# A change to a kernel

A Trainium2 kernel in Tile. Each change is traced through the code before it is run; then its result is given, and at the end why.

## The inputs

From the reference program:

~~~python
D_MODEL = 1024
BATCH = 1
SEQ = 512
DEPTH = 2
N_MEM = 256
RMS_EPS = 1e-6
N_SUBNORMS = 6
ML_HEADS = 4
ML_QK_DIM = D_MODEL // 2 // ML_HEADS
ML_V_DIM = D_MODEL // ML_HEADS
ML_CHUNK = 64
ML_GATE_CAP = 15.0
ML_IN_WIDTH = 2 * ML_HEADS * ML_QK_DIM + 2 * D_MODEL + 2 * ML_HEADS
SB_HEADS = 16
SB_HEAD_DIM = D_MODEL // SB_HEADS
SB_BLOCK = 128
XA_HEADS = 4
XA_HEAD_DIM = D_MODEL // XA_HEADS
D_FF = -(-8 * D_MODEL // (3 * 256)) * 256
N_ML_LAYERS = (DEPTH + 1) // 2
N_SB_LAYERS = DEPTH // 2
DEPTH_2 = 1
N_META = 16
HGRN_HEAD_V = 128
HGRN_WIDTH = D_MODEL // 2
HGRN_HEADS = HGRN_WIDTH // HGRN_HEAD_V
HGRN_EXPAND = 128
HGRN_KDIM = HGRN_HEADS * HGRN_EXPAND
CHUNK = 64
POOL_WINDOWS = (2, 4, 8, 16)
POOL_GROUPS = len(POOL_WINDOWS)
POOL_WIDTH = D_MODEL // 2
POOL_GROUP_DIM = POOL_WIDTH // POOL_GROUPS
D_FF_2 = 2816
CONV_WIDTH = 3
EPS = 1e-6
LOG_FLOOR = 1e-30
SPLITS = (HGRN_KDIM, HGRN_KDIM, HGRN_WIDTH, HGRN_WIDTH, POOL_WIDTH, D_MODEL, D_MODEL)
def setup_inputs(seed=0):
    out = dict(first_inputs(seed))
    for name, value in second_inputs(seed + 1).items():
        if name != "x":
            out[name + "_2"] = value
    return out
def setup_inputs(seed=0):
    import zlib
    import numpy as np
    out = dict(_drawn_inputs(seed))
    spreads = {}
    factors = {'ml_head_gain': 2.762,
     'meta_tokens_2': 2.862,
     'mix_norm_post_2': 3.044,
     'hgrn_out_norm_2': 5.481,
     'pool_scale_2': 4.024,
     'ffn_norm_post_2': 3.34,
     'ffn_conv_b_2': 8.0}
    for name, (base, spread) in spreads.items():
        noise = np.random.default_rng([zlib.crc32(name.encode()), seed]).standard_normal(out[name].shape)
        drawn = base * np.exp(spread * noise) if base else spread * noise
        out[name] = __import__('jax').numpy.asarray(drawn.astype(out[name].dtype))
    for name, factor in factors.items():
        out[name] = (out[name] * factor).astype(out[name].dtype)
    return out
~~~

## The kernel

This version passes the check below. Parts that the changes do not touch are left out, as marked.

~~~python
from collections import deque
from contextlib import ExitStack
import concourse.bass as bass
import concourse.tile as tile
from concourse import mybir
from concourse.masks import make_identity
from concourse._compat import with_exitstack
dt = mybir.dt
F32 = dt.float32
F32R = dt.float32r
BF16 = dt.bfloat16
U32 = dt.uint32
# ... lines 13 to 16 left out
P = 128
D = 1024
KC = D // P
S = 512
NM = 16
T = NM + S
EPS = 1e-6
FF = 2816
FC = FF // P
PH = ((0, 2), (2, 4), (4, 6), (6, 8), (8, 11))
HA = (16, 272)
HB = (272, 528)
SLOT = 1056
TABLES = {
# ... lines 31 to 40 left out
    def free(self):
        self.k.free_slots[self.cls].append(self.i)
class K:
    def __init__(self, ctx, tc, I, out, dbg=None):
        self.tc, self.nc, self.I, self.out = tc, tc.nc, I, out
        self.dbg_out = dbg or {}
        nc = self.nc
        self.V, self.A, self.G, self.E = nc.vector, nc.scalar, nc.gpsimd, nc.tensor
        self.cp = ctx.enter_context(tc.tile_pool(name="cp", bufs=1))
# ... lines 50 to 55 left out
        self.banks = {}
        self.xT = self.cp.tile([P, KC, T], F32, tag="xT", name="xT")
        self.HN = self.cp.tile([P, KC, 2, T], F32R, tag="HN", name="HN")
# ... lines 59 to 72 left out
    def S(self, dtype=F32, cls="A", name="s"):
        s = Slot(self, cls)
        s.i = self.free_slots[cls].popleft()
        s.t = self.sp.tile([P, SLOT], dtype, tag=s.i, name=self.nm(name))
        return s
    def set_banks(self, mm, at, o=0):
# ... lines 79 to 84 stand in the diff
        return self.pp.tile([P, 512], F32, tag=f"b{i}", name=self.nm("ps"))
    def tmp(self, tag, shape, dtype=F32, bufs=2):
        return self.np_.tile([P] + list(shape), dtype, tag=tag, name=self.nm(tag), bufs=bufs)
# ... lines 88 to 90 left out
    def act(self, out, in_, func, **kw):
        st = TABLES.get(func)
        if st is not None and st != self.table:
            p = self.A.preload_act_table_set(st).ins
            for i in self.table_users:
                self.after(p, i)
            self.table, self.table_load, self.table_users = st, p, []
        r = self.A.activation(out, in_, func, **kw)
        if st is not None:
            self.after(r.ins, self.table_load)
            self.table_users.append(r.ins)
        return r
    def after(self, ins, prev):
        self.tc.add_manual_dep(
            ins,
            prev.name,
            mybir.DependencyInfo(mybir.DependencyClass.NoSync, mybir.DependencyReason.DATA),
            reason="table order",
        )
    def mm3(self, ps, l, r, start, stop):
        (lh, ll), (rh, rl) = l, r
        mm = self.E.matmul
        mm(ps, lh, rh, start=start, stop=False)
        mm(ps, lh, rl, start=False, stop=False)
        mm(ps, ll, rh, start=False, stop=stop)
    def loadw(self, src, k0, nk, c0, ncol):
        raw = self.S(F32, "W", "wr")
        hi = self.S(F32R, "W", "wh")
# ... lines 119 to 126 left out
    def wpair(self, src, c0, ncol=256, kr=(0, KC), base=0):
        per = max(1, 1024 // ncol)
        nk = kr[1] - kr[0]
        parts = -(-nk // per)
        step = -(-nk // parts)
        ks, slots = [], []
        for k0 in range(kr[0], kr[1], step):
            a, b = self.loadw(src, k0, min(step, kr[1] - k0), c0, ncol)
            ks += a
            slots += b
        return [(h, l) for _, h, l in ks], slots
    def lin(self, w, j, act, rng, evac, ncol=P):
        ps = self.B()[:, : rng[1] - rng[0]]
        n = len(w)
        for k in range(n):
            h, l = w[k]
            c = slice(j * P, j * P + P)
            a = act(k)
            self.mm3(ps, (h[:, c], l[:, c]), (a[0][:, rng[0] : rng[1]], a[1][:, rng[0] : rng[1]]), k == 0, k == n - 1)
        evac(ps)
    def linN(self, w, act, t0, tn, evac):
        ncol = w[0][0].shape[-1]
        ps = self.B()[:tn, :ncol]
        n = len(w)
        for k in range(n):
            a = act(k)
            self.mm3(ps, (a[0][:, t0 : t0 + tn], a[1][:, t0 : t0 + tn]), w[k], k == 0, k == n - 1)
        evac(ps)
# ... lines 155 to 230 stand in the diff
        full = [(rngs[0][0], rngs[1][1])] if rngs[1][1] - rngs[0][0] <= 512 else rngs
        for p in range(nf):
            w, sl = ws(p * 256)
# ... lines 234 to 238 left out
        rest = [ws(p * 256) for p in range(nf, 4)]
        nxt = None
        for hi_, rng in enumerate(rngs):
            for p in range(nf, 4):
                w, sl = rest[p - nf]
                for j in range(2):
                    self.lin(w, j, act, rng, evac(2 * p + j, rng))
                if hi_ == 1:
                    for s in sl:
# ... lines 248 to 255 stand in the diff
    def consts(self):
        V, A, G, nc = self.V, self.A, self.G, self.nc
        c = lambda name, shape, d=F32: self.cp.tile(shape, d, tag=name, name=name)
        self.ident = c("ident", [P, P])
# ... lines 260 to 262 left out
        self.eps = c("eps", [P, 1])
        V.memset(self.eps, EPS)
        gn = c("gn", [P, 256])
        I = self.I
# ... lines 267 to 270 left out
        rows2 = [
            I[n].rearrange("l (c p) -> (l c) p", p=P)
            for n in ("ffn_norm_pre_2", "ffn_norm_post_2", "pool_scale_2", "hgrn_out_norm_2", "hgrn_lower_bounds_2")
        ]
# ... lines 275 to 281 stand in the diff
            for a in rr:
                nc.scalar.dma_start(st[r0 : r0 + a.shape[0]], a)
# ... lines 284 to 289 left out
        self.g_norm = lambda l, i: g((l * 6 + i) * 8)
        self.g_mem, self.g_head, self.g_mixpre, self.g_mixpost = g(96), g(104), g(112), g(120)
        self.g_fpre, self.g_fpost, self.g_pool, self.g_onorm, self.g_lb = g(128), g(136), g(144), g(148), g(152)
        self.g_cw = lambda w: g(156 + w * FC)
        self.g_cb = g(156 + 3 * FC)
    def load_x(self):
        I, nc = self.I, self.nc
        sl = []
        for ti in range(4):
# ... lines 299 to 312 stand in the diff
        raw = []
        for m in range(2):
# ... lines 315 to 317 left out
            ss = self.tmp("st1", [8], bufs=4)
# ... lines 319 to 329 left out
        for c in range(0, KC, 2):
            o = self.S(F32R, "A", "memT")
            ps = self.B("mm")
            for i in range(2):
                for m in range(2):
# ... lines 335 to 341 stand in the diff
        for s in raw:
            s.free()
        return out
    def kv_begin(self, layer):
        return self.memn(), self.wpair(self.I["xa_w_kv"][layer], 0)
    def kv(self, layer, begun=None):
        mt, w0 = begun or self.kv_begin(layer)
        W = self.I["xa_w_kv"][layer]
# ... lines 350 to 368 left out
    def xattn(self, layer, first):
        nc, V, A, E = self.nc, self.V, self.A, self.E
        kT, v = self.kvt
        W = self.I["xa_w_q"][layer]
        qs = {}
# ... lines 374 to 380 stand in the diff
            for h in range(nfst):
# ... lines 382 to 388 left out
        def att(h):
            qv = qs[h].t[:, :1024].rearrange("p (c t) -> p c t", c=2)
            pT = [self.B("at") for _ in range(2)]
            for tp in range(2):
# ... lines 393 to 403 left out
                        )
# ... lines 405 to 411 stand in the diff
                for i in range(2):
                    ti = tp * 2 + i
                    V.tensor_scalar_mul(e[:, i], e[:, i], st[:, 6 + i : 7 + i])
# ... lines 415 to 437 left out
                att(h - 1)
# ... lines 439 to 450 stand in the diff
                    actf(w, n, j, rng, *hid(n))
# ... lines 452 to 454 left out
        ys = [self.S(F32, "A", "y") for _ in range(4)]
        def down(ph):
            k0, k1 = 2 * PH[ph][0], 2 * PH[ph][1]
# ... lines 458 to 464 stand in the diff
                    for rng in one(down_rngs):
                        d = ys[p].t.rearrange("p (c t) -> p c t", c=2)[:, j, rng[0] : rng[1]]
                        if ph == 0:
                            self.lin(w, j, act, rng, lambda ps: self.A.copy(d, ps))
                        else:
# ... lines 470 to 484 stand in the diff
            if p == PH[done][1]:
                down(done)
                done += 1
# ... lines 488 to 499 stand in the diff
        self.lin(w[1][0], j, self.hn, rng, up)
    def mlstm(self):
        nc, V, A, E = self.nc, self.V, self.A, self.E
        I = self.I
        W = I["ml_w_in"][0]
# ... lines 505 to 508 left out
        wg = self.S(F32, "A", "wg")
# ... lines 510 to 513 left out
        bg = self.tmp("st1", [8], bufs=4)
# ... lines 515 to 521 left out
        ps = self.B("at")
        for rng in (HA, HB):
            o = ps[:64, rng[0] - NM : rng[1] - NM]
            for k in range(KC):
                a = self.hn(k)
                self.mm3(o, (wgsv[:, 0, k], wgsv[:, 1, k]), (a[0][:, rng[0] : rng[1]], a[1][:, rng[0] : rng[1]]), k == 0, k == KC - 1)
        wg.free()
        wgs.free()
# ... lines 530 to 536 stand in the diff
            rngs = ((NM, T),)
            wq, s1 = self.wpair(W, h * P, ncol=P)
            wk, s2 = self.wpair(W, 512 + h * P, ncol=P)
# ... lines 540 to 549 stand in the diff
        def att(h, qk, v, og):
            q, k = qk.t[:, :512], qk.t[:, 512:1024]
            sel = self.ident[0:4, h : h + 1].to_broadcast([4, P])
# ... lines 553 to 556 left out
            for si in range(4):
                n0 = si * P
# ... lines 559 to 565 stand in the diff
                    self.act(dd[:, P:w], Mb[:, n0 + P :], AF.Exp, scale=-1.0, bias=acol[:, si, h : h + 1])
                V.tensor_mul(Ps[si], dd[:, :w], sps[:, :w])
            den = self.B("at")
            for si in range(4):
                E.matmul(den[:, si * P :], self.ones, Ps[si], start=si == 0, stop=si == 3)
            eb = self.B("at")
            E.matmul(eb, sel, em, start=True, stop=True)
            num = [self.B("at") for _ in range(2)]
# ... lines 574 to 580 stand in the diff
            hv = qk.t[:, :1024].rearrange("p (c t) -> p c t", c=2)
            for c in range(2):
                V.tensor_mul(hv[:, c], da, num[c])
            sq = pt[0].t[:, :1024].rearrange("p (c t) -> p c t", c=2)
            self.act(sq, hv, AF.Square)
            for hf in range(2):
                ts_ = slice(hf * 256, hf * 256 + 256)
# ... lines 588 to 594 stand in the diff
                    V.scalar_tensor_tensor(hv[:, c, ts_], hv[:, c, ts_], self.g_head(n), r, op0=ALU.mult, op1=ALU.mult)
            ogv = og.t[:, :1024].rearrange("p (c t) -> p c t", c=2)
# ... lines 597 to 601 left out
        for h in range(4):
            og = self.S(F32, "A", "og")
# ... lines 604 to 610 stand in the diff
        self.act(tmp[32:36], th[32:36], AF.Abs)
        self.act(tmp[32:36], tmp[32:36], AF.Exp, scale=-15.0)
# ... lines 613 to 620 left out
        gsc = self.S(F32, "A", "gsc")
# ... lines 622 to 628 stand in the diff
        V.tensor_tensor_scan(M, lf, z[0:4], 0.0, op0=ALU.max, op1=ALU.max)
        V.tensor_add(em, M, Bc)
        self.act(em, em, AF.Exp, scale=-1.0)
        acol = c("acol", [P, 4, 4])
        ps = self.B("at")
        for ti in range(4):
# ... lines 635 to 637 left out
        g2.free()
# ... lines 639 to 644 stand in the diff
            if prev:
# ... lines 646 to 649 left out
    def sb(self, first):
# ... lines 651 to 657 stand in the diff
        A.copy(mk_b, mk)
# ... lines 659 to 663 left out
        qk = {}
        def proj_v(g, w, rng):
            if g not in vp:
                vp[g] = [self.S(F32, "A", "v") for _ in range(2)]
                for s in vp[g]:
# ... lines 669 to 684 stand in the diff
            o = self.B("o")
            E.matmul(o.rearrange("p (a t) -> p a t", a=4), zb, id_b.rearrange("p (a t) -> p a t", a=1).to_broadcast([P, 4, P]), start=True, stop=False)
            for ti in range(4):
                for od in range(2):
# ... lines 689 to 694 left out
                    u = self.S(F32, "A", "u")
# ... lines 696 to 702 stand in the diff
                    at = self.B("at")[:, :n]
# ... lines 704 to 721 stand in the diff
            s.free()
        for g in range(4):
# ... lines 724 to 730 stand in the diff
            if g < 3:
                w, sl = self.wpair(W, 2 * D + (g + 1) * 256)
# ... lines 733 to 738 left out
    def mix(self, first):
        nc, V, A, E, G = self.nc, self.V, self.A, self.E, self.G
        I = self.I
        W = I["w_in_2"][0]
# ... lines 743 to 753 left out
        V.tensor_scalar(lb[:, 4:8], lb[:, 0:4], -1.0, 1.0, op0=ALU.mult, op1=ALU.add)
        mk8 = self.cp.tile([P, 7, P], dt.uint8, tag="mk8", name="mk8")
# ... lines 756 to 762 stand in the diff
# ... lines 763 to 767 left out
        def load_qf(hd):
            return [self.wpair(W, c + hd * P, ncol=P) for c in (0, 512)]
        def proj_qf(hd, w, rng):
            t0, t1 = rng
            if hd not in qks:
                qks[hd] = self.S(F32, "A", "qk")
# ... lines 774 to 783 stand in the diff
            for rng in (FA, FB):
                proj_qf(hd, w, rng)
# ... lines 786 to 797 stand in the diff
        def proj_i(pr):
# ... lines 799 to 807 stand in the diff
        qks, fsl = {}, {}
        def att(h_, og, iv, im):
# ... lines 810 to 813 left out
            V.tensor_scalar(f, f, L1, L0, op0=ALU.mult, op1=ALU.add)
            V.tensor_scalar_max(f, f, 1e-30)
# ... lines 816 to 822 stand in the diff
            self.act(tmp, tmp, AF.Ln)
# ... lines 824 to 826 left out
            acc = self.S(F32, "A", "acc")
# ... lines 828 to 903 left out
            sq = sfs.t[:, T:]
            self.act(sq, ob, AF.Square)
            for t0, t1 in (MA, FB):
# ... lines 907 to 913 stand in the diff
                V.tensor_mul(oc, oc, og.t[:, j * T + t0 : j * T + t1])
                self.split(oc, self.OT[:, h_, 0, t0:t1], self.OT[:, h_, 1, t0:t1])
# ... lines 916 to 925 left out
        def pool(pr):
            w, sl = self.wpair(W, 2048 + pr * 256)
            for j in range(2):
                g = 2 * pr + j
                wd = 2 << g
# ... lines 931 to 937 stand in the diff
                    V.tensor_add(dst[:, d:], src[:, d:], src[:, : T - d])
                    src, dst, oth, d = dst, oth, dst, 2 * d
# ... lines 940 to 943 left out
                nc.sync.dma_start(pj, I["pool_proj_2"][0, g])
                for rng in (MA, FB):
# ... lines 946 to 961 stand in the diff
# ... lines 962 to 965 left out
        for pr in range(2):
            iv, im = proj_i(pr)
# ... lines 968 to 976 left out
        for p in range(4):
            g = {}
            for gi in range(2):
                w, sl = self.wpair(W, 2560 + gi * D + p * 256)
# ... lines 981 to 987 stand in the diff
            wb, s2 = self.wpair(I["w_branch_pool_2"][0], p * 256, kr=(0, 4))
# ... lines 989 to 1004 left out
    def convglu(self, w, n, j, rng, hi, lo):
        V, A = self.V, self.A
# ... lines 1007 to 1009 left out
# ... lines 1010 to 1017 stand in the diff
            return f
        for t0, t1 in (HA, HB):
            if rng[0] <= t0 and t1 <= rng[1]:
# ... lines 1021 to 1027 stand in the diff
        self.lin(w[1][0], j, self.hn, rng, up)
        if t1 == T:
            s.free()
    def store(self, rng):
        for ti in range((rng[0] - NM) // P, (rng[1] - NM) // P):
# ... lines 1033 to 1043 left out
        ps = self.B("at")
# ... lines 1045 to 1049 left out
def model_kernel(ctx, tc, I, out, dbg=None, stop=None):
# ... lines 1051 to 1130 stand in the diff
    "mix_norm_post_2", "w_in_2", "hgrn_lower_bounds_2", "hgrn_out_norm_2", "w_branch_hgrn_2", "pool_proj_2",
    "pool_scale_2", "w_branch_pool_2", "w_out_2", "ffn_norm_pre_2", "ffn_norm_post_2", "ffn_w_gate_2",
# ... lines 1133 to 1141 left out
    arrays, I = {}, {}
# ... lines 1143 to 1145 left out
        I[name] = nc.dram_tensor(f"in_{name}_dram", a.shape, _mybir.dt.from_np(a.dtype), kind="ExternalInput").ap()
# ... lines 1147 to 1151 left out
~~~

## The check

Each version is built for the chip and then run in the instruction-level simulator with its race detector on. The run must end, and the outputs must be finite and agree with the reference within bounds. A version can fail by a data race, a semaphore race, a deadlock, NaN or inf, wrong values, a read of memory that it has not written, or a refusal by the build. The simulator fills memory that was never written with NaN and refuses most reads of bytes that still belong to an earlier tile. Tile gives a tile its slot at its first write; tiles of one tag take their slots in the order in which the code first writes them, while other ready work may be reordered; a deadlock over slots is found when the kernel is built.

## Change 1, to the kernel above

~~~diff
--- before.py
+++ after.py
@@ -79,6 +79,8 @@
         self.banks["mm"] = deque(range(mm))
         self.banks["at"] = deque(range(mm, mm + at))
         self.banks["o"] = deque(range(mm + at, mm + at + o))
+        self.banks["st"] = deque([7])
+        assert mm + at + o <= 7
     def B(self, cls="mm"):
         i = self.banks[cls].popleft()
         self.banks[cls].append(i)
@@ -155,76 +157,108 @@
     def split(self, src, hi, lo, gain=None):
         self.A.copy(hi, src)
         self.V.tensor_sub(lo, src, hi.bitcast(F32))
-    def rstd(self, ss, n, dim, out):
-        l = self.tmp("n1", [272], bufs=4)[:, :n]
-        v = self.tmp("n1", [272], bufs=4)[:, :n]
-        self.act(l, ss, AF.Ln, scale=1.0 / dim, bias=self.eps[:, 0:1])
-        self.V.tensor_scalar(v, ss, 1.0 / dim, EPS, op0=ALU.mult, op1=ALU.add)
+    def rstd(self, ss, n, dim, out, r2=None):
+        n1 = lambda: self.tmp("n1", [272], bufs=5)[:, :n]
+        V = self.V
+        l, v = n1(), n1()
+        if r2 is None:
+            self.act(l, ss, AF.Ln, scale=1.0 / dim, bias=self.eps[:, 0:1])
+            V.tensor_scalar(v, ss, 1.0 / dim, EPS, op0=ALU.mult, op1=ALU.add)
+        else:
+            V.scalar_tensor_tensor(v, ss, 1.0 / dim, r2, op0=ALU.mult, op1=ALU.mult)
+            self.act(l, v, AF.Ln, bias=self.eps[:, 0:1])
+            V.tensor_scalar_add(v, v, EPS)
         self.act(out, l, AF.Exp, scale=-0.5)
-        t = self.tmp("n1", [272], bufs=4)[:, :n]
-        self.V.tensor_mul(t, out, out)
-        self.V.scalar_tensor_tensor(t, t, -0.5, v, op0=ALU.mult, op1=ALU.mult)
-        self.V.scalar_tensor_tensor(out, t, 1.5, out, op0=ALU.add, op1=ALU.mult)
-    def prenorm(self, rng, g):
+        t = n1()
+        V.tensor_mul(t, out, out)
+        V.scalar_tensor_tensor(t, t, -0.5, v, op0=ALU.mult, op1=ALU.mult)
+        V.scalar_tensor_tensor(out, t, 1.5, out, op0=ALU.add, op1=ALU.mult)
+    def new_rb(self):
+        self.RB = self.tmp("rb", [T], bufs=2)
+    def gsplit(self, c, rng, g):
+        t0, t1 = rng
+        x = self.xT[:, c, t0:t1]
+        hi = self.HN[:, c, 0, t0:t1]
+        self.A.mul(hi, x, g(c))
+        self.V.scalar_tensor_tensor(self.HN[:, c, 1, t0:t1], x, g(c), hi.bitcast(F32), op0=ALU.mult, op1=ALU.subtract)
+    def xstat(self, rng):
         t0, t1 = rng
         n = t1 - t0
-        acc = self.tmp("n2", [2, 272], bufs=4)[:, :, :n]
+        acc = self.tmp("n2", [2, 272], bufs=3)[:, :, :n]
         for c in range(0, KC, 2):
             x = self.xT[:, c : c + 2, t0:t1]
             if c == 0:
                 self.act(acc, x, AF.Square)
             else:
-                sq = self.tmp("n2", [2, 272], bufs=4)[:, :, :n]
+                sq = self.tmp("n2", [2, 272], bufs=3)[:, :, :n]
                 self.act(sq, x, AF.Square)
                 self.V.tensor_add(acc, acc, sq)
-        ps = self.B("mm")[:, :n]
+        ps = self.B("st")[:, :n]
         for i in range(2):
             self.E.matmul(ps, self.ones, acc[:, i], start=i == 0, stop=i == 1)
-        r = self.tmp("n1", [272], bufs=4)[:, :n]
-        self.rstd(ps, n, D, r)
-        for c in range(0, KC, 2):
-            h = self.tmp("n2", [2, 272], bufs=4)[:, :, :n]
-            for i in range(2):
-                self.V.scalar_tensor_tensor(h[:, i], self.xT[:, c + i, t0:t1], g(c + i), r, op0=ALU.mult, op1=ALU.mult)
-            self.split(h, self.HN[:, c : c + 2, 0, t0:t1], self.HN[:, c : c + 2, 1, t0:t1])
-    def postnorm(self, rng, y, yacc, g):
+        self.rstd(ps, n, D, self.RB[:, t0:t1])
+    def rcols(self, t0s):
+        rc = self.tmp("rc", [8], bufs=2)
+        for i, (t0, tn) in enumerate(t0s):
+            ps = self.B("st")
+            self.E.transpose(ps[:tn, :P], self.RB[:, t0 : t0 + tn], self.ident)
+            self.V.tensor_copy(rc[:tn, i : i + 1], ps[:tn, 0:1])
+        return rc
+    def postnorm(self, rng, y, yacc, g, rpre, after):
         t0, t1 = rng
         n = t1 - t0
-        ps = self.B("mm")[:, :n]
+        V = self.V
+        n1 = lambda: self.tmp("n1", [272], bufs=5)[:, :n]
+        ps = self.B("st")[:, :n]
         self.E.matmul(ps, self.ones, yacc[:, t0:t1], start=True, stop=True)
-        r = self.tmp("n1", [272], bufs=4)[:, :n]
-        self.rstd(ps, n, D, r)
+        r = self.tmp("n1", [272], bufs=5)[:, :n]
+        if rpre is None:
+            self.rstd(ps, n, D, r)
+        else:
+            r2 = n1()
+            V.tensor_mul(r2, rpre[:, t0:t1], rpre[:, t0:t1])
+            self.rstd(ps, n, D, r, r2)
+            V.tensor_mul(r, r, rpre[:, t0:t1])
+        rb = r.rearrange("p (o t) -> p o t", o=1).to_broadcast([P, 2, n])
         for c in range(0, KC, 2):
             yc = y(c)[:, :, t0:t1]
-            for i in range(2):
-                self.V.scalar_tensor_tensor(yc[:, i], yc[:, i], g(c + i), r, op0=ALU.mult, op1=ALU.mult)
+            if rpre is None:
+                V.tensor_mul(yc, yc, rb)
+            else:
+                for i in range(2):
+                    V.scalar_tensor_tensor(yc[:, i], yc[:, i], g(c + i), r, op0=ALU.mult, op1=ALU.mult)
             x = self.xT[:, c : c + 2, t0:t1]
-            self.V.tensor_add(x, x, yc)
+            V.tensor_add(x, x, yc)
+            if after is not None:
+                for i in range(2):
+                    self.gsplit(c + i, rng, after)
     def hn(self, k):
         return self.HN[:, k, 0], self.HN[:, k, 1]
     def ot(self, k):
         return self.OT[:, k, 0], self.OT[:, k, 1]
-    def outproj(self, ws, act, gpost, after, rngs, nf=1, pre=None, yprev=None):
+    def outproj(self, ws, act, gpost, after, rngs, nf=1, pre=None, yprev=None, ext=None):
+        rpre = self.RB if yprev is not None else None
         if yprev is None:
             ys = [self.S(F32, "A", "y") for _ in range(4)]
         else:
             ys = yprev
         y = lambda c: ys[c // 2].t.rearrange("p (c t) -> p c t", c=2)
         yacc = self.tmp("yacc", [T], bufs=1)
+        last = after == self.store
         def evac(n, rng):
             def f(ps):
                 t0, t1 = rng
                 d = y(n)[:, n % 2, t0:t1]
                 src = ps
                 if yprev is None:
-                    self.A.copy(d, ps)
+                    self.A.mul(d, ps, gpost(n))
                 else:
                     self.V.tensor_add(d, d, ps)
                     src = d
                 if n == 0:
                     self.act(yacc[:, t0:t1], src, AF.Square)
                 else:
-                    sq = self.tmp("t", [528], bufs=5)[:, : t1 - t0]
+                    sq = self.tmp("t", [528], bufs=4)[:, : t1 - t0]
                     self.act(sq, src, AF.Square)
                     self.V.tensor_add(yacc[:, t0:t1], yacc[:, t0:t1], sq)
             return f
@@ -248,8 +282,19 @@
                         s.free()
             if hi_ == 0 and pre is not None:
                 nxt = pre()
-            self.postnorm(rng, y, yacc, gpost)
-            after(rng)
+            if hi_ == 0 and not last:
+                self.new_rb()
+            if last:
+                self.postnorm(rng, y, yacc, gpost, rpre, None)
+                after(rng)
+                continue
+            self.postnorm(rng, y, yacc, gpost, rpre, after)
+            if hi_ == 0 and ext:
+                for c in range(KC):
+                    self.gsplit(c, (ext, rng[0]), after)
+                self.xstat((ext, rng[1]))
+            else:
+                self.xstat(rng)
         for s in ys:
             s.free()
         return nxt
@@ -275,7 +320,7 @@
         rows2.append(I["ffn_conv_w_2"].rearrange("l w (c p) -> (l w c) p", p=P))
         rows2.append(I["ffn_conv_b_2"].rearrange("l (c p) -> (l c) p", p=P))
         for i, rr in enumerate((rows, rows2)):
-            st = self.tmp("n2", [2, 272], bufs=4).rearrange("p a b -> p (a b)")[:, :P]
+            st = self.tmp("n2", [2, 272], bufs=3).rearrange("p a b -> p (a b)")[:, :P]
             if i:
                 V.memset(st[96:], 0.0)
             r0 = 0
@@ -299,14 +344,17 @@
             s = self.S(F32, "A", "xl")
             nc.sync.dma_start(s.t[:, :D], I["x"][0, ti * P : ti * P + P, :])
             sl.append(s)
+        self.new_rb()
+        g = self.g_norm(0, 0)
         for hf in range(2):
+            t0 = NM + hf * 256
             for c in range(KC):
                 ps = self.B("mm" if c % 2 else "at")
                 for i in range(2):
                     self.E.transpose(ps[:, i * P : i * P + P], sl[hf * 2 + i].t[:, c * P : c * P + P], self.ident)
-                d = self.xT[:, c, NM + hf * 256 : NM + hf * 256 + 256]
-                (self.A.copy if c % 2 else self.V.tensor_copy)(d, ps[:, :256])
-            self.prenorm((HA, HB)[hf], self.g_norm(0, 0))
+                self.V.tensor_copy(self.xT[:, c, t0 : t0 + 256], ps[:, :256])
+                self.gsplit(c, (t0, t0 + 256), g)
+            self.xstat((HA, HB)[hf])
         for s in sl:
             s.free()
     def memn(self):
@@ -335,7 +383,7 @@
                     self.E.transpose(ps[:, i * 256 + m * P : i * 256 + m * P + P], raw[m].t[:, (c + i) * P : (c + i + 1) * P], self.ident)
             ov = o.t[:, :1024].rearrange("p (c h t) -> p c h t", c=2, h=2)
             for i in range(2):
-                f = self.tmp("n2", [2, 272], bufs=4)[:, 0, :256]
+                f = self.tmp("n2", [2, 272], bufs=3)[:, 0, :256]
                 self.V.tensor_scalar_mul(f, ps[:, i * 256 : i * 256 + 256], self.g_mem(c + i))
                 self.split(f, ov[:, i, 0], ov[:, i, 1])
             out.append(o)
@@ -374,7 +422,7 @@
         def q_evac(h, j, rng):
             def f(ps):
                 qv = qs[h].t[:, :1024].rearrange("p (c t) -> p c t", c=2)
-                A.copy(qv[:, j, rng[0] - NM : rng[1] - NM], ps)
+                V.tensor_mul(qv[:, j, rng[0] - NM : rng[1] - NM], ps, self.RB[:, rng[0] : rng[1]])
             return f
         nfst = len(first)
         for rng in (HA, HB):
@@ -405,7 +453,7 @@
                 st = self.tmp("st1", [8], bufs=4)
                 V.tensor_reduce(st[:, 0:2], ps.rearrange("p (i m) -> p i m", i=2), axis=AX.X, op=ALU.max)
                 V.tensor_scalar_mul(st[:, 2:4], st[:, 0:2], -1.0 / 16)
-                e = self.tmp("t", [528], bufs=5)[:, :512].rearrange("p (i m) -> p i m", i=2)
+                e = self.tmp("t", [528], bufs=4)[:, :512].rearrange("p (i m) -> p i m", i=2)
                 for i in range(2):
                     self.act(e[:, i], ps[:, i * 256 : i * 256 + 256], AF.Exp, scale=1.0 / 16, bias=st[:, 2 + i : 3 + i], accum_out=st[:, 4 + i : 5 + i])
                 V.reciprocal(st[:, 6:8], st[:, 4:6])
@@ -439,12 +487,12 @@
         att(3)
         for s in kT + v:
             s.free()
-    def ffn(self, gu, Wd, first, actf, gpost, after, rngs, down_rngs=None, pre=None, nf=1):
+    def ffn(self, gu, Wd, first, actf, gpost, after, rngs, down_rngs=None, pre=None, nf=1, nlead=2, ext=None):
         down_rngs = down_rngs or rngs
         hid = lambda k: self.ot(k % 8)
         one = lambda r: [(r[0][0], r[1][1])] if r[1][1] - r[0][0] <= 512 else r
         def gu_pair(p):
-            w = gu(p)
+            w = gu(p, 256)
             for rng in one(rngs):
                 for j in range(2):
                     n = 2 * p + j
@@ -458,7 +506,7 @@
             ws = lambda c0: self.wpair(Wd, c0, kr=(k0, k1))
             act = lambda k: hid(k0 + k)
             if ph == len(PH) - 1:
-                return self.outproj(ws, act, gpost, after, down_rngs, nf=nf, pre=pre, yprev=ys)
+                return self.outproj(ws, act, gpost, after, down_rngs, nf=nf, pre=pre, yprev=ys, ext=ext)
             for p in range(4):
                 w, sl = ws(p * 256)
                 for j in range(2):
@@ -470,15 +518,15 @@
                             self.lin(w, j, act, rng, lambda ps: self.V.tensor_add(d, d, ps))
                 for s in sl:
                     s.free()
-        nfst = len(first)
+        first = first + [gu(n, P) for n in range(len(first), nlead)]
         for rng in rngs:
-            for p in range(nfst):
-                for j in range(2):
-                    actf(first[p], 2 * p + j, j, rng, *hid(2 * p + j))
+            for n in range(nlead):
+                actf(first[n], n, 0, rng, *hid(n))
         for w in first:
             for x in w:
                 for s in x[1]:
                     s.free()
+        nfst = nlead // 2
         done = 0
         for p in range(nfst, FC // 2):
             gu_pair(p)
@@ -488,12 +536,15 @@
         return down(len(PH) - 1)
     def swiglu_gu(self, layer):
         W = self.I["ffn_w_gate_up"][layer]
-        return lambda p: [self.wpair(W, p * 256), self.wpair(W, FF + p * 256)]
+        return lambda p, nc_: [self.wpair(W, p * nc_, nc_), self.wpair(W, FF + p * nc_, nc_)]
     def swiglu(self, w, n, j, rng, hi, lo):
         t0, t1 = rng
-        sg = self.tmp("t", [528], bufs=5)[:, : t1 - t0]
-        h = self.tmp("t", [528], bufs=5)[:, : t1 - t0]
-        self.lin(w[0][0], j, self.hn, rng, lambda ps: self.act(sg, ps, AF.Silu))
+        sg = self.tmp("t", [528], bufs=4)[:, : t1 - t0]
+        h = self.tmp("t", [528], bufs=4)[:, : t1 - t0]
+        def gate(ps):
+            self.V.tensor_mul(sg, ps, self.RB[:, t0:t1])
+            self.act(sg, sg, AF.Silu)
+        self.lin(w[0][0], j, self.hn, rng, gate)
         def up(ps):
             self.V.tensor_mul(h, sg, ps)
             self.split(h, hi[:, t0:t1], lo[:, t0:t1])
@@ -530,7 +581,8 @@
         gs = self.S(F32, "A", "gs")
         g2 = self.S(F32, "A", "g2")
         th, tmp = gs.t[:64, :512], gs.t[:64, 512:1024]
-        self.act(th, ps[:64], AF.Tanh, scale=1.0 / 15, bias=bg[:64, 1:2])
+        V.tensor_mul(th, ps[:64], self.RB[:64, NM:T])
+        self.act(th, th, AF.Tanh, scale=1.0 / 15, bias=bg[:64, 1:2])
         def proj(h):
             qk = self.S(F32, "A", "qk")
             v = self.S(F32, "A", "v")
@@ -540,10 +592,11 @@
             wv, s3 = self.wpair(W, 1024 + h * 256)
             for ri, rng in enumerate(rngs):
                 d = slice(rng[0] - NM, rng[1] - NM)
-                self.lin(wq, 0, self.hn, rng, lambda ps: A.copy(qk.t[:, d], ps))
-                self.lin(wk, 0, self.hn, rng, lambda ps: A.mul(qk.t[:, 512 + rng[0] - NM : 512 + rng[1] - NM], ps, float(P) ** -0.5))
+                self.lin(wq, 0, self.hn, rng, lambda ps: V.tensor_mul(qk.t[:, d], ps, self.RB[:, rng[0] : rng[1]]))
+                self.lin(wk, 0, self.hn, rng, lambda ps: V.scalar_tensor_tensor(
+                    qk.t[:, 512 + rng[0] - NM : 512 + rng[1] - NM], ps, float(P) ** -0.5, self.RB[:, rng[0] : rng[1]], op0=ALU.mult, op1=ALU.mult))
                 for ti in range((rng[0] - NM) // P, (rng[1] - NM) // P):
-                    self.linN(wv, self.hn, NM + ti * P, P, lambda ps: A.copy(v.t[:, ti * 256 : ti * 256 + 256], ps))
+                    self.linN(wv, self.hn, NM + ti * P, P, lambda ps: A.mul(v.t[:, ti * 256 : ti * 256 + 256], ps, rc[:, ti : ti + 1]))
             for s in s1 + s2 + s3:
                 s.free()
             return qk, v
@@ -559,7 +612,7 @@
                 w = 512 - n0
                 sps = self.B("at")
                 E.matmul(sps[:, :w], k[:, n0 : n0 + P], q[:, n0:], start=True, stop=True)
-                dd = self.tmp("t", [528], bufs=5)
+                dd = self.tmp("t", [528], bufs=4)
                 V.scalar_tensor_tensor(dd[:, :P], Mb[:, n0 : n0 + P], acol[:, si, h : h + 1], mask, op0=ALU.subtract, op1=ALU.max)
                 self.act(dd[:, :P], dd[:, :P], AF.Exp, scale=-1.0)
                 if w > P:
@@ -574,7 +627,7 @@
             for c in range(2):
                 for si in range(4):
                     E.matmul(num[c][:, si * P :], v.t[:, si * 256 + c * P : si * 256 + c * P + P], Ps[si], start=si == 0, stop=si == 3)
-            da = self.tmp("t", [528], bufs=5)[:, :512]
+            da = self.tmp("t", [528], bufs=4)[:, :512]
             self.act(da, den, AF.Abs)
             V.tensor_max(da, da, eb)
             V.reciprocal(da, da)
@@ -588,7 +641,7 @@
                 ss = self.B("at")[:, :256]
                 for c in range(2):
                     E.matmul(ss, self.ones, sq[:, c, ts_], start=c == 0, stop=c == 1)
-                r = self.tmp("n1", [272], bufs=4)[:, :256]
+                r = self.tmp("n1", [272], bufs=5)[:, :256]
                 self.rstd(ss, 256, 256, r)
                 for c in range(2):
                     n = 2 * h + c
@@ -604,7 +657,11 @@
             wo, s4 = self.wpair(W, 2048 + h * 256)
             for rng in (HA, HB) if h == 0 else ((NM, T),):
                 for j in range(2):
-                    self.lin(wo, j, self.hn, rng, lambda ps: self.act(og.t[:, j * 512 + rng[0] - NM : j * 512 + rng[1] - NM], ps, AF.Sigmoid))
+                    d = og.t[:, j * 512 + rng[0] - NM : j * 512 + rng[1] - NM]
+                    def oe(ps):
+                        V.tensor_mul(d, ps, self.RB[:, rng[0] : rng[1]])
+                        self.act(d, d, AF.Sigmoid)
+                    self.lin(wo, j, self.hn, rng, oe)
             for s in s4:
                 s.free()
             ogs.append(og)
@@ -622,7 +679,7 @@
         lf, Bc = gsb.t[0:4, :512], gsb.t[0:4, 512:1024]
         M, em = gsc.t[0:4, :512], gsc.t[0:4, 512:1024]
         A.copy(lf, l[32:36])
-        z = self.tmp("t", [528], bufs=5)[:, :512]
+        z = self.tmp("t", [528], bufs=4)[:, :512]
         V.memset(z[0:4], 0.0)
         V.tensor_tensor_scan(Bc, lf, z[0:4], 0.0, op0=ALU.add, op1=ALU.add)
         V.scalar_tensor_tensor(lf, th[0:4], 15.0, Bc, op0=ALU.mult, op1=ALU.subtract)
@@ -639,6 +696,7 @@
         gsb.free()
         self.dbg("a", lf)
         self.dbg("M", M)
+        rc = self.rcols([(NM + i * P, P) for i in range(4)])
         prev = None
         for h in range(4):
             cur = (*proj(h), ogs[h])
@@ -651,7 +709,7 @@
         nc, V, A, E, G = self.nc, self.V, self.A, self.E, self.G
         W = self.I["sb_w_qkv"][0]
         c_ = lambda name, shape, d=F32: self.cp.tile(shape, d, tag=name, name=name)
-        mk = self.tmp("t", [528], bufs=5)[:, :P]
+        mk = self.tmp("t", [528], bufs=4)[:, :P]
         V.memset(mk, 0.0)
         G.affine_select(out=mk, in_=mk, pattern=[[-1, P]], compare_op=ALU.is_ge, fill=-30000.0, base=-1, channel_multiplier=1)
         mk_b = c_("mk_b", [P, P], BF16)
@@ -669,16 +727,15 @@
                     G.memset(s.t[:, :768].rearrange("p (a x) -> p a x", x=192)[:, :, 64:128], 0.0)
             for ti in range((rng[0] - NM) // P, (rng[1] - NM) // P):
                 dst = vp[g][ti // 2].t[:, (ti % 2) * 384 : (ti % 2) * 384 + 384].rearrange("p (a x y) -> p a x y", a=2, y=64)[:, :, 0::2, :]
-                self.linN(w, self.hn, NM + ti * P, P, lambda ps: A.copy(dst, ps.rearrange("p (a x y) -> p a x y", a=2, y=64)))
-        def proj_qk(g, wq, wk, rng):
-            for j in range(2):
-                p = 2 * g + j
-                if p not in qk:
-                    qk[p] = self.S(F32, "A", "qk")
-                s = qk[p].t
-                d = slice(rng[0] - NM, rng[1] - NM)
-                self.lin(wq, j, self.hn, rng, lambda ps: A.mul(s[:, d], ps, 0.125))
-                self.lin(wk, j, self.hn, rng, lambda ps: A.copy(s[:, 512 + rng[0] - NM : 512 + rng[1] - NM], ps))
+                self.linN(w, self.hn, NM + ti * P, P, lambda ps: A.mul(dst, ps.rearrange("p (a x y) -> p a x y", a=2, y=64), rc[:, ti : ti + 1]))
+        def proj_qk(p, wq, wk, j, rng):
+            if p not in qk:
+                qk[p] = self.S(F32, "A", "qk")
+            s = qk[p].t
+            d = slice(rng[0] - NM, rng[1] - NM)
+            r = self.RB[:, rng[0] : rng[1]]
+            self.lin(wq, j, self.hn, rng, lambda ps: V.scalar_tensor_tensor(s[:, d], ps, 0.125, r, op0=ALU.mult, op1=ALU.mult))
+            self.lin(wk, j, self.hn, rng, lambda ps: V.tensor_mul(s[:, 512 + rng[0] - NM : 512 + rng[1] - NM], ps, r))
         def att(g, j):
             p = 2 * g + j
             q, k = qk[p].t[:, :512], qk[p].t[:, 512:1024]
@@ -696,7 +753,7 @@
                     b, nb = u.t[:, :n], u.t[:, 512 : 512 + n]
                     self.act(b, z, AF.Sigmoid)
                     self.act(nb, z, AF.Sigmoid, scale=-1.0)
-                    rest = self.tmp("t", [528], bufs=5)
+                    rest = self.tmp("t", [528], bufs=4)
                     V.memset(rest[:, n : n + 1], 1.0)
                     V.tensor_tensor_scan(rest[:, :n][:, ::-1], nb[:, ::-1], nb[:, ::-1], 1.0, op0=ALU.mult, op1=ALU.min)
                     V.tensor_mul(b, b, rest[:, 1 : n + 1])
@@ -704,18 +761,22 @@
                     for si in range(ti + 1):
                         E.transpose(at[:, si * P : si * P + P], b[:, si * P : si * P + P], self.ident)
                     u.free()
-                    ab = self.tmp("t", [528], bufs=5)[:, :n]
+                    ab = self.tmp("t", [528], bufs=4)[:, :n]
                     A.copy(ab, at)
                     for si in range(ti + 1):
                         vt = vp[g][si // 2].t[:, (si % 2) * 384 + j * 192 + 64 * od :][:, :P]
                         E.matmul(o[:, tt], vt, ab[:, si * P : si * P + P], start=False, stop=ti == 3 and od == 1 and si == ti)
             self.split(o, self.OT[:, p, 0, NM:T], self.OT[:, p, 1, NM:T])
             qk[p].free()
+        first = first + [[self.wpair(W, c + P, P) for c in (0, D)]]
         for rng in (HA, HB):
-            proj_qk(0, first[0][0], first[1][0], rng)
+            for p in range(2):
+                proj_qk(p, first[p][0][0], first[p][1][0], 0, rng)
         for x in first:
-            for s in x[1]:
-                s.free()
+            for y in x:
+                for s in y[1]:
+                    s.free()
+        rc = self.rcols([(NM + i * P, P) for i in range(4)])
         w, sl = self.wpair(W, 2 * D)
         proj_v(0, w, (NM, T))
         for s in sl:
@@ -724,7 +785,8 @@
             if g < 3:
                 wq, s1 = self.wpair(W, (g + 1) * 256)
                 wk, s2 = self.wpair(W, D + (g + 1) * 256)
-                proj_qk(g + 1, wq, wk, (NM, T))
+                for j in range(2):
+                    proj_qk(2 * g + 2 + j, wq, wk, j, (NM, T))
                 for s in s1 + s2:
                     s.free()
             att(g, 0)
@@ -756,7 +818,7 @@
         mk = []
         for li in range(7):
             h = 1 << li
-            m = self.tmp("t", [528], bufs=5)[:, :P]
+            m = self.tmp("t", [528], bufs=4)[:, :P]
             G.memset(m, 0.0)
             r = m.rearrange("p (b a h) -> p b a h", a=2, h=h)[:, :, 1, :]
             nb = P // (2 * h)
@@ -774,10 +836,12 @@
                 if hd % 2 == 0:
                     fsl[hd // 2] = self.S(F32, "A", "fs")
             q, f = qks[hd].t, fsl[hd // 2].t[:, (hd % 2) * T : (hd % 2) * T + T]
-            self.lin(w[0][0], 0, self.hn, rng, lambda ps: A.copy(q[:, t0:t1], ps))
+            r = self.RB[:, t0:t1]
+            self.lin(w[0][0], 0, self.hn, rng, lambda ps: V.tensor_mul(q[:, t0:t1], ps, r))
             def fe(ps):
-                self.act(f[:, t0:t1], ps, AF.Sigmoid)
-                self.act(q[:, T + t0 : T + t1], ps, AF.Sigmoid, scale=-1.0)
+                V.tensor_mul(f[:, t0:t1], ps, r)
+                self.act(q[:, T + t0 : T + t1], f[:, t0:t1], AF.Sigmoid, scale=-1.0)
+                self.act(f[:, t0:t1], f[:, t0:t1], AF.Sigmoid)
             self.lin(w[1][0], 0, self.hn, rng, fe)
         def full_qf(hd):
             w = load_qf(hd)
@@ -786,12 +850,17 @@
             for x in w:
                 for s in x[1]:
                     s.free()
+        def sig(d, rng):
+            def f(ps):
+                V.tensor_mul(d, ps, self.RB[:, rng[0] : rng[1]])
+                self.act(d, d, AF.Sigmoid)
+            return f
         def proj_og(pr):
             og = self.S(F32, "A", "og")
             w, sl = self.wpair(W, 1536 + pr * 256)
             for j in range(2):
                 for rng in (MA, FB):
-                    self.lin(w, j, self.hn, rng, lambda ps: self.act(og.t[:, j * T + rng[0] : j * T + rng[1]], ps, AF.Sigmoid))
+                    self.lin(w, j, self.hn, rng, sig(og.t[:, j * T + rng[0] : j * T + rng[1]], rng))
             for s in sl:
                 s.free()
             return og
@@ -799,9 +868,9 @@
             iv = self.S(F32, "A", "iv")
             im = self.tmp("im", [256], bufs=2)
             w, sl = self.wpair(W, 1024 + pr * 256)
-            self.linN(w, self.hn, 0, NM, lambda ps: A.copy(im[:NM], ps))
+            self.linN(w, self.hn, 0, NM, lambda ps: A.mul(im[:NM], ps, rc[:NM, 4:5]))
             for ti in range(4):
-                self.linN(w, self.hn, NM + ti * P, P, lambda ps: A.copy(iv.t[:, ti * 256 : ti * 256 + 256], ps))
+                self.linN(w, self.hn, NM + ti * P, P, lambda ps: A.mul(iv.t[:, ti * 256 : ti * 256 + 256], ps, rc[:, ti : ti + 1]))
             for s in sl:
                 s.free()
             return iv, im
@@ -816,7 +885,7 @@
             V.tensor_scalar_mul(k, k, L1)
             sfs = self.S(F32, "A", "sf")
             sf, lf = sfs.t[:, :T], sfs.t[:, T:]
-            tmp = self.tmp("t", [528], bufs=5)
+            tmp = self.tmp("t", [528], bufs=4)
             V.tensor_scalar_max(lf, f, 2.0**-40)
             self.act(lf, lf, AF.Ln)
             V.tensor_scalar(tmp, f, 2.0**40, 1.0, op0=ALU.mult, op1=ALU.min)
@@ -907,7 +976,7 @@
                 n = t1 - t0
                 ss = self.B("at")[:, :n]
                 E.matmul(ss, self.ones, sq[:, t0:t1], start=True, stop=True)
-                r = self.tmp("n1", [272], bufs=4)[:, :n]
+                r = self.tmp("n1", [272], bufs=5)[:, :n]
                 self.rstd(ss, n, P, r)
                 oc = ob[:, t0:t1]
                 V.scalar_tensor_tensor(oc, oc, self.g_onorm(h_), r, op0=ALU.mult, op1=ALU.mult)
@@ -931,7 +1000,7 @@
                 sl2 = [self.S(F32, "A", "pl") for _ in range(2)]
                 a, b, c = sl2[0].t[:, :T], sl2[0].t[:, T:], sl2[1].t[:, :T]
                 for rng in (FA, FB):
-                    self.lin(w, j, self.hn, rng, lambda ps: A.copy(a[:, rng[0] : rng[1]], ps))
+                    self.lin(w, j, self.hn, rng, lambda ps: V.tensor_mul(a[:, rng[0] : rng[1]], ps, self.RB[:, rng[0] : rng[1]]))
                 src, dst, oth, d = a, b, c, 1
                 while d < wd:
                     V.tensor_copy(dst[:, :d], src[:, :d])
@@ -946,16 +1015,18 @@
                     t0, t1 = rng
                     ps = self.B("at")[:, : t1 - t0]
                     E.matmul(ps, pj, dst[:, t0:t1], start=True, stop=True)
-                    f = self.tmp("t", [528], bufs=5)[:, : t1 - t0]
+                    f = self.tmp("t", [528], bufs=4)[:, : t1 - t0]
                     A.mul(f, ps, self.g_pool(g))
                     self.split(f, self.OT[:, 4 + g, 0, t0:t1], self.OT[:, 4 + g, 1, t0:t1])
                 for s in sl2:
                     s.free()
             for s in sl:
                 s.free()
+        first = first + load_qf(1)
         for rng in (FA, FB):
             for hd in range(2):
                 proj_qf(hd, first[2 * hd : 2 * hd + 2], rng)
+        rc = self.rcols([(NM + i * P, P) for i in range(4)] + [(0, NM)])
         for x in first:
             for s in x[1]:
                 s.free()
@@ -981,7 +1052,7 @@
                 g[gi] = self.S(F32, "A", "sg")
                 for j in range(2):
                     for rng in (MA, FB):
-                        self.lin(w, j, self.hn, rng, lambda ps: self.act(g[gi].t[:, j * T + rng[0] : j * T + rng[1]], ps, AF.Sigmoid))
+                        self.lin(w, j, self.hn, rng, sig(g[gi].t[:, j * T + rng[0] : j * T + rng[1]], rng))
                 for s in sl:
                     s.free()
             wa, s1 = self.wpair(I["w_branch_hgrn_2"][0], p * 256, kr=(0, 4))
@@ -1010,8 +1081,8 @@
         x, y = s.t[:, :T], s.t[:, T:]
         def gate(t0, t1, g0):
             def f(ps):
-                A.copy(x[:, g0:t1], ps)
-                self.act(y[:, t0:t1], ps[:, t0 - g0 :], AF.Identity, scale=self.g_cw(2)(n), bias=self.g_cb(n))
+                V.tensor_mul(x[:, g0:t1], ps, self.RB[:, g0:t1])
+                self.act(y[:, t0:t1], x[:, t0:t1], AF.Identity, scale=self.g_cw(2)(n), bias=self.g_cb(n))
                 for d in (1, 2):
                     V.scalar_tensor_tensor(y[:, t0:t1], x[:, t0 - d : t1 - d], self.g_cw(2 - d)(n), y[:, t0:t1], op0=ALU.mult, op1=ALU.add)
                 self.act(y[:, t0:t1], y[:, t0:t1], AF.Gelu_apprx_tanh)
@@ -1021,7 +1092,7 @@
                 g0 = t0 - 2 if t0 == NM else t0
                 self.lin(w[0][0], j, self.hn, (g0, t1), gate(t0, t1, g0))
         t0, t1 = rng
-        h = self.tmp("t", [528], bufs=5)[:, : t1 - t0]
+        h = self.tmp("t", [528], bufs=4)[:, : t1 - t0]
         def up(ps):
             V.tensor_mul(h, y[:, t0:t1], ps)
             self.split(h, hi[:, t0:t1], lo[:, t0:t1])
@@ -1051,80 +1122,62 @@
     k = K(ctx, tc, I, out, dbg)
     halves = (HA, HB)
     k.partition(11, 11)
-    k.set_banks(4, 4)
+    k.set_banks(4, 3)
     k.consts()
     k.load_x()
     k.load_meta()
-    k.set_banks(3, 5)
+    k.set_banks(3, 4)
     k.mlstm()
     k.dbg("ml", k.OT[:, :, :, NM:].bitcast(F32))
     for l in range(2):
         if l == 1:
-            k.set_banks(3, 4, 1)
+            k.set_banks(2, 4, 1)
             k.weights(11)
             k.sb(first)
         if stop == f"mix{l}":
             return
-        k.set_banks(5, 3)
+        k.set_banks(6, 1)
         k.weights(10)
         wo = I["ml_w_out"][0] if l == 0 else I["sb_w_out"][0]
         begun = k.outproj(
-            lambda c0: k.wpair(wo, c0),
-            k.ot,
-            k.g_norm(l, 1),
-            lambda rng: k.prenorm(rng, k.g_norm(l, 2)),
-            halves,
-            nf=4,
-            pre=lambda: k.kv_begin(l),
+            lambda c0: k.wpair(wo, c0), k.ot, k.g_norm(l, 1), k.g_norm(l, 2), halves, nf=4, pre=lambda: k.kv_begin(l)
         )
         k.dbg(f"x{l}1", k.xT)
         k.kv(l, begun)
-        k.set_banks(3, 5)
+        k.set_banks(3, 4)
         k.weights(12)
         k.xattn(l, [])
         gu = k.swiglu_gu(l)
-        k.set_banks(5, 3)
+        k.set_banks(6, 1)
         k.weights(18)
         first = k.outproj(
-            lambda c0: k.wpair(I["xa_w_o"][l], c0),
-            k.ot,
-            k.g_norm(l, 3),
-            lambda rng: k.prenorm(rng, k.g_norm(l, 4)),
-            halves,
-            nf=2,
-            pre=lambda: [gu(0)],
+            lambda c0: k.wpair(I["xa_w_o"][l], c0), k.ot, k.g_norm(l, 3), k.g_norm(l, 4), halves, nf=1, pre=lambda: [gu(0, P)]
         )
         k.dbg(f"x{l}2", k.xT)
         if l == 0:
             wn = I["sb_w_qkv"][0]
-            pre = lambda: [k.wpair(wn, 0), k.wpair(wn, D)]
-            aft = lambda rng: k.prenorm(rng, k.g_norm(1, 0))
+            pre = lambda: [[k.wpair(wn, c, P) for c in (0, D)]]
+            aft, ext = k.g_norm(1, 0), None
         else:
             wn = I["w_in_2"][0]
-            pre = lambda: [k.wpair(wn, c, ncol=P) for c in (0, 512, P, 512 + P)]
-            aft = lambda rng: k.prenorm((0, 272) if rng is HA else rng, k.g_mixpre)
-        first = k.ffn(gu, I["ffn_w_down"][l], first, k.swiglu, k.g_norm(l, 5), aft, halves, pre=pre, nf=2)
+            pre = lambda: [k.wpair(wn, c, P) for c in (0, 512)]
+            aft, ext = k.g_mixpre, 0
+        first = k.ffn(
+            gu, I["ffn_w_down"][l], first, k.swiglu, k.g_norm(l, 5), aft, halves, pre=pre, nf=1, nlead=4, ext=ext
+        )
         k.dbg(f"x{l}3", k.xT)
-    k.set_banks(3, 5)
+    k.set_banks(3, 4)
     k.weights(12)
     k.mix(first)
-    k.set_banks(5, 3)
+    k.set_banks(6, 1)
     k.weights(18)
-    wg = lambda p: [k.wpair(I["ffn_w_gate_2"][0], p * 256), k.wpair(I["ffn_w_up_2"][0], p * 256)]
+    wg = lambda p, nc_: [k.wpair(I["ffn_w_gate_2"][0], p * nc_, nc_), k.wpair(I["ffn_w_up_2"][0], p * nc_, nc_)]
     m2 = ((14, 272), HB)
-    first = k.outproj(
-        lambda c0: k.wpair(I["w_out_2"][0], c0),
-        k.hn,
-        k.g_mixpost,
-        lambda rng: k.prenorm(rng, k.g_fpre),
-        m2,
-        nf=2,
-        pre=lambda: [wg(0)],
-    )
+    first = k.outproj(lambda c0: k.wpair(I["w_out_2"][0], c0), k.hn, k.g_mixpost, k.g_fpre, m2, nf=1, pre=lambda: [wg(0, P)])
     k.dbg("x4", k.xT)
     k.gates = {}
     k.weights(14)
-    k.ffn(wg, I["ffn_w_down_2"][0], first, k.convglu, k.g_fpost, k.store, halves, nf=2)
+    k.ffn(wg, I["ffn_w_down_2"][0], first, k.convglu, k.g_fpost, k.store, halves, nf=2, nlead=2)
 _INS = [
     "x", "mem", "mem_norm_gain", "norm_gains", "ml_w_in", "ml_b_gate", "ml_head_gain", "ml_w_out", "sb_w_qkv",
     "sb_w_out", "xa_w_q", "xa_w_kv", "xa_w_o", "ffn_w_gate_up", "ffn_w_down", "meta_tokens_2", "mix_norm_pre_2",
~~~

### Trace

1. Diff walk.
   - `set_banks`: adds class "st" on bank 7 and asserts `mm + at + o <= 7`.
   - `rstd`: optional `r2`; tag n1 goes from 4 to 5 bufs.
   - `prenorm` is replaced by `new_rb` (tag rb, 2 bufs of T), `gsplit`, `xstat` and `rcols` (tag rc).
   - `postnorm` gains `rpre` and `after`; `outproj` gains `ext`; gpost moves to the evacuation when `yprev is None`.
   - Tag t goes from 5 to 4 bufs, tag n2 from 4 to 3.
   - `load_x`: gsplit per chunk, then xstat.
   - Evacuations in xattn, swiglu, mlstm, sb, mix and convglu multiply by RB or by rc columns.
   - `ffn`: `nlead` narrow weight groups and `ext`.
   - `model_kernel`: bank counts, nf, and `ext` set to None or 0.

2. Banks. The calls are (4,3), (3,4), (2,4,1) and (6,1), which sum to 7 each, so bank 7 belongs to "st" alone and the assertion holds. In mlstm `att` the "at" count falls from 5 to 4. Suppose the omitted lines put `Mb` in the first of the four. The score tile of si=3 then wants Mb's bank. Mb's last reader, the `dd[:, :P]` instruction of si=3, does not need that score tile, so it can run, release Mb and let the matmul start. No cycle arises from the printed lines. The mix `att` body is left out and stays undecided.

3. Scratch tags. `postnorm` with `rpre` uses r, r2, l, v and t in tag n1: five tiles, five bufs. `xstat` needs acc plus one sq in n2: three suffice. swiglu needs sg and h in t: four suffice. Bytes per partition: rb adds 2*528*4 = 4224 and n1 adds 1088, while n2 gives back 2176 and t gives back 2112. Net growth is 1024 plus the small rc. The full total cannot be formed, and the growth is small.

4. Weight slots. A 256-column `wpair` over 8 k-chunks makes two parts. With a hi and a lo slot per part (as `wr` and `wh` suggest) that is 4 slots. A 128-column one has per=8, one part, 2 slots. The outproj with nf=1 holds 3*4 = 12, and `gu(0, P)` adds 4, giving 16 of 18. `nlead=4` holds four groups of 4 = 16 of 18. At mix entry, first holds 4 and `load_qf(1)` adds 4: 8 of 12. At sb, 4+4 = 8 of 11. The free loops match the nesting: sb has lists of lists, mix has a flat list. No exhaustion is visible.

5. Algebra. HN now holds x*g and RB holds r. swiglu computes silu(RB*gate) times a raw up, so the down output lacks one factor r. `postnorm` forms v = ss/D * r2, then out = (v+eps)^-0.5, then r = out*rpre. That restores the factor exactly. With `yprev is None`, `A.mul(d, ps, gpost(n))` scales the data, while `src = ps` keeps the square unscaled, so the statistic is right. `rpre = self.RB` is taken on entry, before `new_rb()`, so the down pass keeps the old tile, and two bufs cover old and new. `after == self.store` is true only for the last ffn.

6. Operands. `rcols` transposes `RB[:, t0:t0+tn]`, 128 by tn, into `ps[:tn, :P]` and copies column 0. RB is equal across partitions because `self.ones` sums them (assuming it is all ones, as its use as a reducer implies), so column 0 is r per token. Each multiply by RB has one PSUM input and one SBUF input. The Trainium skill's PSUM page allows a VectorE instruction at most one tensor input from PSUM, and that holds here. `rc` is a closure name assigned before `proj`, `proj_v` or `proj_i` is called.

7. Who writes RB and HN for each reader's columns? In layers 0 and 1, load_x writes HN for 16..272 and 272..528, and `xstat` covers HA and HB. The readers in mlstm, xattn, swiglu and sb use NM..T or HA and HB. Covered. For convglu, m2 = ((14,272), HB), so gsplit and xstat cover 14..528, and the gate reads from g0 = 14. Covered.

8. Now the mix layer, which also reads the 16 meta columns. The old code ran `k.prenorm((0, 272) if rng is HA else rng, k.g_mixpre)`. The new code passes `aft, ext = k.g_mixpre, 0` and the branch reads:
   `if hi_ == 0 and ext:`
   Is 0 treated as a request for columns 0..16? With hi_=0 and ext=0 the condition evaluates to 0, which is false. The else branch runs `self.xstat(rng)` with rng = HA = (16, 272). The loop `self.gsplit(c, (ext, rng[0]), after)` never runs, for any call: the other values of ext are None. In the second trip, hi_=1, the else branch runs with HB. So after this ffn, HN is written for 16..528 and RB for 16..528 only.

9. Are those columns filled elsewhere under the same names? HN is a persistent cp tile. The printed writes to it before mix are load_x's gsplit (from NM) and postnorm's gsplit over rng (from 16). `load_meta` is partly left out and untouched by the diff. The old code wrote HN 0..16 at exactly the removed prenorm, and `load_meta` cannot write the RB made by `new_rb()` in this last outproj, which comes much later. So RB[:, 0:16] of the current tile has no writer on any printed path. No earlier RB tile got 0..16 either, as all ranges start at 16.

10. Are they read? Yes, explicitly: `rc = self.rcols([(NM + i * P, P) for i in range(4)] + [(0, NM)])` gives the fifth item t0=0, tn=16, so the transpose reads `self.RB[:, 0:16]`. `proj_i` also does `self.linN(w, self.hn, 0, NM, ...)`, reading HN columns 0..16 of every chunk. The definition of FA is left out, but these two reads do not depend on it. Both are unconditional.

11. Could this end as merely wrong values? The bytes of RB 0..16 were not written by this tile nor, at those columns, by an earlier rb tile, so they are either NaN fill or bytes the tile does not own. HN 0..16 is in the same state. Finite garbage is not what the simulator supplies. The meta tokens feed the recurrence and any NaN would spread, but the root and first event is the unwritten read.

12. Weighing. Banks, slots, scratch counts and algebra close on the printed lines; only the omitted mix body under four "at" banks stays open as a possible build deadlock. The certain fault, on every schedule, is `ext=0` being falsy: the meta columns of RB and HN are read without having been written, on entry to mix. The forecast is a refused or flagged read of unwritten memory, with NaN in the output as the alternative face of the same fault.

Verdict before the run: it reads memory that it has not written, or goes out of bounds (chance of passing: 3 in 100).

### Result

The version read memory that it had not written, or went out of bounds.

~~~text
RuntimeError: Attempt to read data for sbuf tensor HN_68 (id: 7) accessed memory that's partially uninitialized
~~~

## Trying a fix

Steps 8 to 10 found it: `HN_68` is the tile `HN`, whose columns 0 to 15 stay unwritten because `ext` is 0 and `if hi_ == 0 and ext:` is false. The repair must tell 0 from None, so that the branch's `gsplit` and `xstat` cover columns 0 to 271.

~~~diff
--- before.py
+++ after.py
@@ -290,5 +290,5 @@
                 continue
             self.postnorm(rng, y, yacc, gpost, rpre, after)
-            if hi_ == 0 and ext:
+            if hi_ == 0 and ext is not None:
                 for c in range(KC):
                     self.gsplit(c, (ext, rng[0]), after)
~~~

With `ext` 0 the branch now splits columns 0 to 15 of every chunk and writes `RB` from 0 to 271, 272 columns, which fits the n1 and n2 tiles. The other calls pass None and stay as they were. What remains open is what the first fault hid, such as the numerical bounds. The mix body under four "at" banks and the space total are open no longer, since the build had already completed when the read failed. Chance of passing: 85 in 100.

The patched version passed the check.

The patched version passed, which confirms the guard as the fault on this path; it was not run on a chip. The patch cures it: `gsplit` now writes `HN` columns 0 to 15 and `xstat` writes `RB` from column 0, before mix reads either. It adds no ordering beyond what those writes need and gives up no part of the change. This guard is the only printed test of `ext`, so no other place needs mending.

## Why change 1 failed

The rule that decides the case is that most reads of memory never written are refused, here that of `HN`; it is the simulator's, and the message shows it. Before the change, `k.prenorm((0, 272) if rng is HA else rng, k.g_mixpre)` wrote the meta columns of HN. A chip would be harmed too (not run): by the code, the meta tokens' projections would use whatever those bytes held.

The trace in hindsight. The forecast was right, and steps 8 to 10 decided it. Step 6 is false in "Each multiply by RB has one PSUM input and one SBUF input": in `postnorm`, `V.tensor_mul(r2, rpre[:, t0:t1], rpre[:, t0:t1])` and `V.tensor_mul(r, r, rpre[:, t0:t1])` take RB with no PSUM input, which is legal as well. Step 7 is loose in "In layers 0 and 1, load_x writes HN": `load_x` runs once and serves only `mlstm`; for xattn, both swiglu calls and sb, HN is written by the `gsplit` calls in `postnorm`, over the same HA and HB, so its finding of coverage stands. Step 2 assumed the place of `Mb` and left the mix body open under four "at" banks. Since the patched version differs only in the guard and passes, the open question over banks is settled for the simulator, and the findings on slots and algebra are confirmed there within the check's bounds. No second fault showed.

To carry over. When a change turns a range start into an optional argument, evaluate its guard with every value passed, 0 included, and check that each column the replaced call wrote still has a writer before its reader.
